# A change to a kernel

A Trainium2 kernel in Tile. Each change is traced through the code before it is run; then its result is given, and at the end why.

## The inputs

From the reference program:

~~~python
D_MODEL = 1024
BATCH = 1
SEQ = 256
DEPTH = 1
D_MIX = D_MODEL
D_ATT = D_MIX // 2
ATT_HEAD_DIM = 64
ATT_HEADS = D_ATT // ATT_HEAD_DIM
D_MLSTM = D_MIX - D_ATT
MLSTM_HEADS = 4
MLSTM_HEAD_DIM = D_MLSTM // MLSTM_HEADS
IN_WIDTH = 3 * D_ATT + 4 * D_MLSTM + 2 * MLSTM_HEADS
MOBA_BLOCK = 256
MOBA_TOPK = 3
MOBA_Q_CHUNK = 32
ROPE_THETA = 10000.0
MLSTM_CHUNK = 128
CONV_WIDTH = 4
N_GROUPS = 4
EXPERTS_PER_GROUP = 8
N_EXPERTS = N_GROUPS * EXPERTS_PER_GROUP
TOP_K_EXPERTS = 2
D_EXPERT = 512
MOE_BLOCK_ROWS = 256
NORM_EPS = 1e-6
NEG_INF = -1e30
kernel_name = "hymba_moba_mlstm_hmoe_layer"
_drawn_inputs = setup_inputs
def setup_inputs(seed: int = 0) -> dict:
    key = jax.random.key(seed)
    ks = jax.random.split(key, 24)
    def nrm(k, shape, scale):
        return jax.random.normal(k, shape, jnp.float32) * scale
    x = nrm(ks[0], (BATCH, SEQ, D_MODEL), 1.0)
    c = nrm(ks[1], (BATCH, D_MODEL), 1.0)
    positions = (jnp.arange(SEQ, dtype=jnp.int32)[None, :]
                 + jax.random.randint(ks[2], (BATCH, 1), 0, 1024, dtype=jnp.int32))
    w_ada = nrm(ks[3], (DEPTH, D_MODEL, 6 * D_MODEL), 0.5 * D_MODEL ** -0.5)
    b_ada = nrm(ks[4], (DEPTH, 6 * D_MODEL), 0.02)
    norm1_g = 1.0 + nrm(ks[5], (DEPTH, D_MODEL), 0.02)
    w_in = nrm(ks[6], (DEPTH, D_MODEL, IN_WIDTH), D_MODEL ** -0.5)
    b_gate = jnp.concatenate([
        nrm(ks[7], (DEPTH, MLSTM_HEADS), 0.1),
        jnp.linspace(3.0, 6.0, MLSTM_HEADS, dtype=jnp.float32)[None, :]
        + nrm(ks[8], (DEPTH, MLSTM_HEADS), 0.1)], axis=-1)
    conv_w = nrm(ks[9], (DEPTH, CONV_WIDTH, 2 * D_MLSTM), CONV_WIDTH ** -0.5)
    conv_b = nrm(ks[10], (DEPTH, 2 * D_MLSTM), 0.02)
    attn_out_g = 1.0 + nrm(ks[11], (DEPTH, D_ATT), 0.02)
    mlstm_out_g = 1.0 + nrm(ks[12], (DEPTH, D_MLSTM), 0.02)
    w_out = nrm(ks[13], (DEPTH, D_MIX, D_MODEL), D_MIX ** -0.5)
    norm2_g = 1.0 + nrm(ks[14], (DEPTH, D_MODEL), 0.02)
    w_rg = nrm(ks[15], (DEPTH, D_MODEL, N_GROUPS), D_MODEL ** -0.5)
    b_rg = nrm(ks[16], (DEPTH, N_GROUPS), 0.01)
    w_re = nrm(ks[17], (DEPTH, D_MODEL, N_EXPERTS), D_MODEL ** -0.5)
    b_re = nrm(ks[18], (DEPTH, N_EXPERTS), 0.01)
    w1 = nrm(ks[19], (DEPTH, N_EXPERTS, D_MODEL, D_EXPERT), D_MODEL ** -0.5)
    w3 = nrm(ks[20], (DEPTH, N_EXPERTS, D_MODEL, D_EXPERT), D_MODEL ** -0.5)
    w2 = nrm(ks[21], (DEPTH, N_EXPERTS, D_EXPERT, D_MODEL), D_EXPERT ** -0.5)
    norm_f_g = 1.0 + nrm(ks[22], (D_MODEL,), 0.02)
    return {"x": x, "c": c, "positions": positions, "w_ada": w_ada, "b_ada": b_ada,
            "norm1_g": norm1_g, "w_in": w_in, "b_gate": b_gate, "conv_w": conv_w,
            "conv_b": conv_b, "attn_out_g": attn_out_g, "mlstm_out_g": mlstm_out_g,
            "w_out": w_out, "norm2_g": norm2_g, "w_rg": w_rg, "b_rg": b_rg,
            "w_re": w_re, "b_re": b_re, "w1": w1, "w3": w3, "w2": w2, "norm_f_g": norm_f_g}
def setup_inputs(seed=0):
    import zlib
    import numpy as np
    out = dict(_drawn_inputs(seed))
    spreads = {}
    factors = {'norm1_g': 8.0,
     'conv_b': 26.945,
     'attn_out_g': 8.0,
     'mlstm_out_g': 8.0,
     'norm2_g': 5.484,
     'b_rg': 8.0,
     'b_re': 8.0,
     'norm_f_g': 8.139}
    for name, (base, spread) in spreads.items():
        noise = np.random.default_rng([zlib.crc32(name.encode()), seed]).standard_normal(out[name].shape)
        drawn = base * np.exp(spread * noise) if base else spread * noise
        out[name] = jnp.asarray(drawn.astype(out[name].dtype))
    for name, factor in factors.items():
        out[name] = (out[name] * factor).astype(out[name].dtype)
    return out
~~~

## The kernel

This version passes the check below. Parts that the changes do not touch are left out, as marked.

~~~python
import math
from contextlib import ExitStack
import concourse.bass as bass
import concourse.tile as tile
from concourse import mybir
from concourse.bass import ds
from concourse._compat import with_exitstack
F32 = mybir.dt.float32
F32R = mybir.dt.float32r
I32 = mybir.dt.int32
U32 = mybir.dt.uint32
AF = mybir.ActivationFunctionType
OP = mybir.AluOpType
AX = mybir.AxisListType
D = 1024
S = 256
# ... lines 17 to 19 left out
EPS = 1e-6
NEG = -1e30
OVQ = 4
# ... lines 23 to 34 stand in the diff
    tc: tile.TileContext,
    x: bass.AP,
# ... lines 37 to 40 left out
    wout: bass.AP,
    wexp: bass.AP,
# ... lines 43 to 49 stand in the diff
    ps = ctx.enter_context(tc.tile_pool(name="ps", bufs=1, space=bass.MemoryType.PSUM))
    def pacc(name):
        return ps.tile([128, 512], F32, name=name, tag="acc", bufs=4)
    def psm(name):
        return ps.tile([128, 512], F32, name=name, tag="sm", bufs=2)
    def pA(name):
        return ps.tile([128, 512], F32, name=name, tag="A", bufs=1)
    def pY(name):
        return ps.tile([128, 512], F32, name=name, tag="Y", bufs=1)
    def u2(name, shape=(128, 512), dt=F32):
        return wk.tile(list(shape), dt, name=name, tag="u2", bufs=6)
    def small(name, shape, dt=F32):
        return cst.tile(list(shape), dt, name=name)
    colt = small("colt", [128, 556])
    nc.sync.dma_start(colt, colp)
    xt = small("xt", [128, 2, D])
    post = small("post", [128, 2], I32)
    nc.scalar.dma_start(post, pos)
    rowt = colt[:, 480:556]
    c_col = colt[:, 0:8]
    n1g = colt[:, 8:16]
    n2g = colt[:, 16:24]
    gain = colt[:, 24:32]
    convb = colt[:, 32:40]
    convw = colt[:, 40:72].rearrange("p (i c) -> p i c", i=4)
    bada = colt[:, 72:120]
    wgate = colt[:, 120:184].rearrange("p (k n) -> p k n", k=8)
    wr = colt[:, 184:472].rearrange("p (k n) -> p k n", k=8)
# ... lines 78 to 84 stand in the diff
    order = []
    for m in range(4):
# ... lines 87 to 93 stand in the diff
    for e in range(0, NE, 4):
        order += [("e", 3 * (e + i) + j, h) for j in range(2) for h in range(2) for i in range(4)]
        order += [("e", 3 * (e + i) + 2, h) for h in range(2) for i in range(4)]
    chunks = {}
    nissued = [0]
    floating = set()
    def behind(i):
# ... lines 101 to 109 stand in the diff
    live = [0]
    keep = [KEEP]
    def issue():
        kind, j, h = order[nissued[0]][:3]
        part = order[nissued[0]][3:]
        if part == (1,):
            nissued[0] += 1
            behind(nc.sync.dma_start(chunks[kind, j, h][:, 1024:2048], srcs[kind][j, :, h * 2048 + 1024:(h + 1) * 2048]))
# ... lines 118 to 128 left out
        elif nissued[0] == len(order):
            for c, n in LAST:
                for key in order[-4:]:
                    src = srcs["e"][key[1], :, h * 2048:(h + 1) * 2048].rearrange("p (f n) -> p f n", f=4)
# ... lines 133 to 137 left out
    def free(n=1, hold=1):
        live[0] -= n
        keep[0] += hold
        fill()
# ... lines 142 to 144 left out
    def big(name, shape, dt=F32):
        live[0] += 1
        keep[0] -= 1
        assert live[0] <= SLOTS and keep[0] >= 0, (name, live, keep)
        return ringp.tile(list(shape), dt, name=name, tag="w", bufs=SLOTS)
# ... lines 150 to 155 left out
    whb = big("whb", [128, 4, 512], F32R)
    wlb = big("wlb", [128, 4, 512], F32R)
    nsplit = [0]
    parts = {}
    def split_to(n):
        while nsplit[0] < min(n, len(subs)):
            i = nsplit[0]
# ... lines 163 to 169 stand in the diff
                done()
            nsplit[0] += 1
    nused = [0]
    def take(kind, j, k):
        assert subs[nused[0]] == (kind, j, k)
        nused[0] += 1
        split_to(nused[0])
        return parts.pop((kind, j, k))
    def ahead():
        split_to(nused[0] + 3)
    cs = small("cs", [128, 8])
    A.activation(cs, c_col, AF.Silu)
    ident = small("ident", [128, 128])
    G.memset(ident, 0.0)
    G.affine_select(ident, ident, [[-1, 128]], OP.not_equal, 1.0, base=0, channel_multiplier=1)
    ones = small("ones", [128, 128])
    V.memset(ones, 1.0)
    gsel = small("gsel", [128, 8])
# ... lines 188 to 192 left out
    wg32 = misc[:, 1280:1536].rearrange("p (k n) -> p k n", k=8)
# ... lines 194 to 197 left out
    G.affine_select(us, ones, [[1, 128]], OP.is_gt, 0.0, base=0, channel_multiplier=-1)
# ... lines 199 to 203 left out
    G.iota(iot, [[1, CAP]], base=1, channel_multiplier=0, allow_small_or_imprecise_dtypes=True)
    ion32 = iot[:, 0:NE]
    ionf = small("ionf", [128, 8])
    G.iota(ionf, [[1, 8]], base=0, channel_multiplier=0, allow_small_or_imprecise_dtypes=True)
    vaug = wk.tile([128, 2, 4, 130], F32, name="vaug", tag="s4", bufs=2)
    V.memset(vaug[:, :, :, 128:130], 1.0)
    posf = small("posf", [128, 2])
    invf = rowt[:, 44:76]
    rt = u2("rt")
    ang, kq, sh_, ch_ = [rt[:, i * 64:(i + 1) * 64].rearrange("p (t f) -> p t f", t=2) for i in range(4)]
    c1 = 6.28125
# ... lines 215 to 241 stand in the diff
        q = small(name + "_q", [128, n])
        V.tensor_scalar(y.bitcast(I32), v.bitcast(I32), -0.5, 1597463007.0, op0=OP.mult, op1=OP.add)
        for _ in range(3):
            V.tensor_tensor(q, y, y, OP.mult)
            V.scalar_tensor_tensor(q, q, -0.5, v, op0=OP.mult, op1=OP.mult)
            V.scalar_tensor_tensor(y, q, 1.5, y, op0=OP.add, op1=OP.mult)
        return y
    def transpose2(src, kk, p):
        for j in range(2):
            for t in range(2):
                T.transpose(p[:, j * 256 + t * 128:j * 256 + t * 128 + 128],
                            src[:, t, (2 * kk + j) * 128:(2 * kk + j + 1) * 128], ident)
# ... lines 254 to 291 stand in the diff
    def mac1(j, k):
        if k == 0:
# ... lines 294 to 303 stand in the diff
            pend.append((j, nstep[0]))
    pend = []
    nstep = [0]
    def cols(wait=0, last=9):
        while pend and pend[0][1] + wait <= nstep[0] and pend[0][0] <= last:
            j = pend.pop(0)[0]
            ada_cols(j, rada[j])
    todo = [(j, k) for j in range(4, 10) for k in range(8)]
    def mac(n):
        nstep[0] += 1
        cols(CDEL, CLAST)
        for _ in range(n):
            if todo:
                mac1(*todo.pop(0))
    def ada_cols(j, r, pf=psm):
# ... lines 319 to 325 stand in the diff
        w = chunks["a", j, h].rearrange("p (k n) -> p k n", k=8)
# ... lines 327 to 344 stand in the diff
            for g in range(4):
                behind(T.matmul(p[32 * g:32 * g + 32, :], cs[:, 4 * kk + g:4 * kk + g + 1].to_broadcast([128, 32]),
                                wt("a", j, 4 * kk + g), start=kk == 0, stop=kk == 1))
            done()
        r = wk.tile([128, 512], F32, name=f"ada{j}", tag="aa", bufs=3)
        A.activation(r, p, AF.Copy)
        return r
    def ada_bcast(j, r, dst, pf=psm):
        p = pf("gbp")
        T.matmul(p, gsel[:, 0:1].to_broadcast([128, 128]), r, start=True, stop=False)
        for b in range(4):
            T.matmul(p[:, b * 128:(b + 1) * 128], bada[:, 4 * j + b:4 * j + b + 1].to_broadcast([128, 128]), ident,
                     start=False, stop=b == 3)
        A.activation(dst, p, AF.Copy)
    def row_bcast(c, dst, pf=psm):
        p = pf("gbp")
        for b in range(4):
            T.matmul(p[:, b * 128:(b + 1) * 128], c[:, b:b + 1].to_broadcast([128, 128]), ident,
                     start=True, stop=True)
        A.activation(dst, p, AF.Copy)
# ... lines 365 to 405 stand in the diff
        for c in range(4):
            o = p[c // 2][:, (c % 2) * 256:(c % 2 + 1) * 256]
            cc = slice(c * 128, (c + 1) * 128)
            T.matmul(o, wh[:, cc], hh[:, k], start=k == 0 and c % 2 == 0, stop=False)
            T.matmul(o, wh[:, cc], hl[:, k], start=False, stop=False)
            T.matmul(o, wl[:, cc], hh[:, k], start=False, stop=k == 7 and c % 2 == 1)
    pk = [pacc("pk0"), pacc("pk1")]
    pq = [pacc("pq0"), pacc("pq1")]
    pv = [pA("pv0"), pY("pv1")]
    for m in range(3):
        j, h = (m + 1) // 2, (m + 1) % 2
        mod_lo(2 * m)
        mod_lo(2 * m + 1)
# ... lines 419 to 454 stand in the diff
        b = u2("ropeb")
        bv = b.rearrange("p (h c f) -> p h c f", h=8, c=2)
        for c in range(2):
            V.tensor_tensor(bv[:, :, c], src[:, :, 1 - c],
                            sinb[:, t, c][:, None, :].to_broadcast([128, 8, 32]), OP.mult)
# ... lines 460 to 503 stand in the diff
        pf = pA("pf")
        T.matmul(pf[:, 0:4], uu[:, 0:128], nlf[:, 0], start=True, stop=True)
        T.matmul(pf[:, 4:8], ones, nlf[:, 0], start=True, stop=False)
        T.matmul(pf[:, 4:8], uu[:, 0:128], nlf[:, 1], start=False, stop=True)
        V.tensor_copy(nF, pf[:, 0:8].rearrange("p (t n) -> p t n", t=2))
        V.scalar_tensor_tensor(nrc, gt[:, :, 0:4], -1.0, nF, op0=OP.mult, op1=OP.subtract)
        pr = pY("pr")
        T.matmul(pr[0:4, 0:256], nlf[:, 0], uu, start=True, stop=False)
        T.matmul(pr[0:4, 128:256], nlf[:, 1], uu[:, 0:128], start=False, stop=False)
        T.matmul(pr[0:4, 0:128], gt[:, 0, 0:4], ident, start=False, stop=False)
# ... lines 514 to 521 stand in the diff
    pvt = {}
    def attn_s(h):
        p = psm("s_ps")
        b, o = h // 2, 64 * (h % 2)
        for t in range(2):
            T.matmul(p[:, t * 128:t * 128 + 128 * (t + 1)], qT[o:o + 64, b, t * 128:(t + 1) * 128],
                     kT[o:o + 64, b, 0:128 * (t + 1)], start=True, stop=True)
# ... lines 529 to 534 left out
        for t in range(2):
            A.activation(e[:, t * 128:t * 128 + 128 * (t + 1)], p[:, t * 128:t * 128 + 128 * (t + 1)], AF.Exp,
                         scale=0.125, bias=mx[:, h, t:t + 1], accum_out=rs[:, h, t:t + 1])
        att[h] = e
    def attn_t(h):
        e = att[h]
        p = pA("pt_ps")
        for b in range(3):
            T.transpose(p[:, b * 128:(b + 1) * 128], e[:, b * 128:(b + 1) * 128], ident)
        pt = u2("ptT", [128, 384])
        A.activation(pt, p[:, 0:384], AF.Copy)
        att[h] = pt
    def attn_pv(h):
        if h % 4 == 0:
            pvt[0] = pY("pv_ps")
        pt = att.pop(h)
        o = (h % 4) * 64
        p = pvt[0]
        vs = slice(h * 64, h * 64 + 64)
        T.matmul(p[:, o:o + 64], pt[:, 0:128], v_sb[:, 0, vs], start=True, stop=True)
        T.matmul(p[:, 256 + o:256 + o + 64], pt[:, 128:256], v_sb[:, 0, vs], start=True, stop=False)
        T.matmul(p[:, 256 + o:256 + o + 64], pt[:, 256:384], v_sb[:, 1, vs], start=False, stop=True)
# ... lines 557 to 570 stand in the diff
        y = rsqrt(ms.rearrange("p t h -> p (t h)"), "ar")
        V.tensor_tensor(rec, rec, y.rearrange("p (t h) -> p t h", t=2), OP.mult)
# ... lines 573 to 595 stand in the diff
        pm = pA("mb_ps")
        T.matmul(pm[:, 0:256], nsel[:, h], mr, start=True, stop=True)
        e = u2("ee", [128, 384])
        A.activation(e[:, 0:256], pm[:, 0:256], AF.Relu, bias=nrc[:, 0, h:h + 1])
        A.activation(e[:, 256:384], pm[:, 128:256], AF.Relu, bias=nrc[:, 1, h:h + 1])
        A.activation(e, e, AF.Exp, scale=-1.0)
        for b in (0, 2):
            G.affine_select(e[:, b * 128:b * 128 + 128], e[:, b * 128:b * 128 + 128], [[1, 128]], OP.is_ge, 0.0,
                            base=0, channel_multiplier=-1)
        SP[h] = e
    def ml_s(h):
        p = psm("ms_ps")
# ... lines 608 to 667 stand in the diff
        for j in range(2):
# ... lines 669 to 689 stand in the diff
    def ml_pv(h):
        sp = SP.pop(h)
        p = pY("mpv")
        T.matmul(p[:, 0:129], sp[:, 0:128], vaug[:, 0, h, 0:129], start=True, stop=True)
# ... lines 694 to 701 stand in the diff
        ahead()
        for t in range(2):
            tt = slice(t * 128, (t + 1) * 128)
# ... lines 705 to 748 stand in the diff
    def resid(n):
        ns = slice(n * 512, (n + 1) * 512)
        for t in range(2):
            y = u2("oy")
            V.tensor_tensor(y, pout[n][t], g1b[:, ns], OP.mult)
            V.tensor_tensor(xt[:, t, ns], xt[:, t, ns], y, OP.add)
            A.activation(u2("scr"), xt[:, t, ns], AF.Square, accum_out=ss2[:, t, n:n + 1])
    def x1_t(n):
        for kk in range(2 * n, 2 * n + 2):
            p = psm("x1p")
            transpose2(xt, kk, p)
            dst = x1T[:, 2 * kk:2 * kk + 2]
            src = p.rearrange("p (j n) -> p j n", j=2)
# ... lines 762 to 849 left out
    def gather(q, kk):
# ... lines 851 to 855 left out
        for k in range(4 * kk, 4 * kk + 4):
            src = p[:, (k % 4) * 128:(k % 4 + 1) * 128]
# ... lines 858 to 863 left out
    for kk in range(2):
# ... lines 865 to 875 left out
    V.tensor_scalar(w1_, ed, 1.0, None, op0=OP.add)
# ... lines 877 to 882 left out
    V.tensor_tensor(oh2, oh2, w2_[:, :, None].to_broadcast([128, 2, 8]), OP.mult)
    V.tensor_tensor(woh, oh1, oh2, OP.add)
    for t in range(2):
        V.tensor_tensor(wm[:, t].rearrange("p (g e) -> p g e", g=4), goh[:, t][:, :, None].to_broadcast([128, 4, 8]),
                        woh[:, t][:, None, :].to_broadcast([128, 4, 8]), OP.mult)
    wov = small("wov", [128, 2, NE])
    V.scalar_tensor_tensor(wov, posm, float(CAP), wm, op0=OP.is_gt, op1=OP.mult)
    cmax = small("cmax", [128, 1])
# ... lines 891 to 896 stand in the diff
    htb = u2("htb", [128, 2, 256])
    pwb = u2("pwb", [128, 2, 256])
    acc = [None] * 4
    def slotw(q):
        p = psm("pw_ps")
        for t in range(2):
            T.transpose(p[:, t * 128:(t + 1) * 128], gwb[:, q % 2, t], ident)
# ... lines 904 to 926 left out
        py = psm("f2")
# ... lines 928 to 944 left out
    def overflow():
# ... lines 946 to 955 left out
        with tc.If(n > CAP):
# ... lines 957 to 963 left out
            with tc.For_i(0, NE, 1) as ev:
# ... lines 965 to 968 left out
                for f in range(4):
                    p = pA("ov1")
                    for w_ in range(2):
                        for kh in range(2):
                            src = wexp[ds(ev * 3 + kh, 1)].rearrange("o p (k f w n) -> p (o k) f w n",
# ... lines 974 to 981 left out
                    src = wexp[ds(ev * 3 + 2, 1)].rearrange("o p (d f n) -> p (o d) f n", d=2, f=4)
# ... lines 983 to 1041 left out
    for i, (c0, n) in enumerate(cols_[1:]):
# ... lines 1043 to 1047 left out
    def finish(i):
        c0, n = cols_[i]
# ... lines 1050 to 1058 left out
    def scale(i):
        c0, n = cols_[i]
# ... lines 1061 to 1079 left out
    V.scalar_tensor_tensor(rf, tq, 1.5, rf, op0=OP.add, op1=OP.mult)
# ... lines 1081 to 1092 left out
def _layout(x, c, positions, w_ada, b_ada, norm1_g, w_in, b_gate, conv_w, conv_b, attn_out_g, mlstm_out_g,
# ... lines 1094 to 1103 left out
    wr = np.concatenate([a(w_re)[0], a(w_rg)[0]], axis=1)
    cols = [col(a(c)[0]), col(a(norm1_g)[0]), col(a(norm2_g)[0]),
            col(np.concatenate([a(attn_out_g)[0], a(mlstm_out_g)[0]])), col(a(conv_b)[0])]
# ... lines 1107 to 1133 left out
    arrays, args = {}, []
# ... lines 1135 to 1143 left out
~~~

## The check

Each version is built for the chip and then run in the instruction-level simulator with its race detector on. The run must end, and the outputs must be finite and agree with the reference within bounds. A version can fail by a data race, a semaphore race, a deadlock, NaN or inf, wrong values, a read of memory that it has not written, or a refusal by the build. The simulator fills memory that was never written with NaN and refuses most reads of bytes that still belong to an earlier tile. Tile gives a tile its slot at its first write; tiles of one tag take their slots in the order in which the code first writes them, while other ready work may be reordered; a deadlock over slots is found when the kernel is built.

## Change 1, to the kernel above

~~~diff
--- before.py
+++ after.py
@@ -23,12 +23,20 @@
 CDEL = 2
 LAST = [(0, 256), (256, 128), (384, 128)]
 CLAST = 7
-MLS = (0, 1, 2, 3)
-CT = (3, 5)
 PIN = 24
-MACS = (2, 2, 1, 0)
 SLOTS = 20
 KEEP = 8
+class InOrder:
+    def __init__(self, engine, keep):
+        self.engine, self.keep = engine, keep
+    def __getattr__(self, name):
+        f = getattr(self.engine, name)
+        def call(*args, **kw):
+            i = f(*args, **kw)
+            if hasattr(i, "ins"):
+                self.keep(i)
+            return i
+        return call
 @with_exitstack
 def tile_hybrid_layer(
     ctx: ExitStack,
@@ -43,7 +51,8 @@
     out: bass.AP,
 ):
     nc = tc.nc
-    V, A, G, T = nc.vector, nc.scalar, nc.gpsimd, nc.tensor
+    pinned = [False]
+    V, A, G, T = [InOrder(e, lambda i: P(i)) for e in (nc.vector, nc.scalar, nc.gpsimd, nc.tensor)]
     cst = ctx.enter_context(tc.tile_pool(name="cst", bufs=1))
     ringp = ctx.enter_context(tc.tile_pool(name="ring", bufs=1))
     wk = ctx.enter_context(tc.tile_pool(name="wk", bufs=1))
@@ -78,7 +87,7 @@
     nfc = colt[:, 472:480]
     srcs = {"a": wada, "i": win, "o": wout, "e": wexp}
     subs = [("i", j, 2 * m + k) for m in range(4) for j in (1, 0, 2) for k in range(2)]
-    subs += [("i", j, k) for j in (3, 4, 6, 5) for k in range(8)]
+    subs += [("i", j, k) for j in (3, 4, 5, 6) for k in range(8)]
     subs += [("o", j, 4 * h + k) for h in range(2) for j in range(2) for k in range(4)]
     def both(kind, j):
         return [(kind, j, 0), (kind, j, 1)]
@@ -87,7 +96,7 @@
         order += [("a", 2 + m // 2, m % 2)] + [("i", j, (m - 1) // 2, (m - 1) % 2) for j in (0, 2) if m > 1]
         order += [("a", m // 2, m % 2)] + [("i", j, m // 2, m % 2) for j in ((1, 0, 2), (1,), (1,), (1, 0, 2))[m]]
     ah = [("a", j, h) for j in range(4, 10) for h in range(2)]
-    ih = [("i", j, h) for j in (3, 4, 6, 5) for h in range(2)] + [("o", 0, 0), ("o", 1, 0)]
+    ih = [("i", j, h) for j in (3, 4, 5, 6) for h in range(2)] + [("o", 0, 0), ("o", 1, 0)]
     for a_, i_ in zip(ah, ih):
         order += [a_, i_]
     order += ah[len(ih):] + [("o", 0, 1), ("o", 1, 1)] + both("a", 10) + both("a", 11)
@@ -101,9 +110,9 @@
         ins = i.ins
         prev = next((x for x in reversed(nc.cur_bb.bb.instructions)
                      if x is not ins and x.engine == ins.engine and x.name not in floating), None)
-        tc.add_manual_dep(ins, prev.name, mybir.DependencyInfo(mybir.DependencyClass.NoSync,
-                                                               mybir.DependencyReason.DATA), reason="order")
-    pinned = [False]
+        if prev is not None:
+            tc.add_manual_dep(ins, prev.name, mybir.DependencyInfo(mybir.DependencyClass.NoSync,
+                                                                   mybir.DependencyReason.DATA), reason="order")
     def P(i):
         if pinned[0]:
             behind(i)
@@ -163,7 +172,7 @@
             kind, j, k = subs[i]
             hi, lo = whb[:, i % 4], wlb[:, i % 4]
             src = wt(kind, j, k)
-            P(A.activation(hi, src, AF.Copy))
+            A.activation(hi, src, AF.Copy)
             G.tensor_tensor(lo, src, hi.bitcast(F32), OP.subtract)
             parts[kind, j, k] = (hi, lo)
             if k % 4 == 3:
@@ -215,27 +224,27 @@
     c2 = 1.9350051879882812e-03
     c3 = 2 * math.pi - c1 - c2
     def rope_angles():
-        P(V.tensor_copy(posf, post))
-        for t in range(2):
-            P(V.tensor_scalar(ang[:, t], invf, posf[:, t:t + 1], None, op0=OP.mult))
-        P(V.tensor_scalar(kq, ang, 1.0 / (2 * math.pi), 12582912.0, op0=OP.mult, op1=OP.add))
-        P(V.tensor_scalar(kq, kq, -12582912.0, None, op0=OP.add))
+        V.tensor_copy(posf, post)
+        for t in range(2):
+            V.tensor_scalar(ang[:, t], invf, posf[:, t:t + 1], None, op0=OP.mult)
+        V.tensor_scalar(kq, ang, 1.0 / (2 * math.pi), 12582912.0, op0=OP.mult, op1=OP.add)
+        V.tensor_scalar(kq, kq, -12582912.0, None, op0=OP.add)
         for cc in (c1, c2, c3):
-            P(V.scalar_tensor_tensor(ang, kq, -cc, ang, op0=OP.mult, op1=OP.add))
-        P(V.tensor_scalar(ang, ang, 0.5, None, op0=OP.mult))
-        P(A.activation(sh_, ang, AF.Sin))
-        P(V.tensor_scalar(kq, ang, -1.0, None, op0=OP.mult))
-        P(V.tensor_tensor(kq, kq, ang, OP.max))
-        P(V.tensor_scalar(kq, kq, -1.0, math.pi / 2, op0=OP.mult, op1=OP.add))
-        P(A.activation(ch_, kq, AF.Sin))
+            V.scalar_tensor_tensor(ang, kq, -cc, ang, op0=OP.mult, op1=OP.add)
+        V.tensor_scalar(ang, ang, 0.5, None, op0=OP.mult)
+        A.activation(sh_, ang, AF.Sin)
+        V.tensor_scalar(kq, ang, -1.0, None, op0=OP.mult)
+        V.tensor_tensor(kq, kq, ang, OP.max)
+        V.tensor_scalar(kq, kq, -1.0, math.pi / 2, op0=OP.mult, op1=OP.add)
+        A.activation(ch_, kq, AF.Sin)
     cosb = misc[:, 640:704].rearrange("p (t f) -> p t f", t=2)
     sinb = misc[:, 1792:1920].rearrange("p (t c f) -> p t c f", t=2, c=2)
     def rope_tables():
-        P(V.tensor_tensor(cosb, sh_, sh_, OP.mult))
-        P(V.tensor_scalar(cosb, cosb, -2.0, 1.0, op0=OP.mult, op1=OP.add))
-        P(V.tensor_tensor(ch_, sh_, ch_, OP.mult))
-        P(V.tensor_scalar(sinb[:, :, 0], ch_, -2.0, None, op0=OP.mult))
-        P(V.tensor_scalar(sinb[:, :, 1], ch_, 2.0, None, op0=OP.mult))
+        V.tensor_tensor(cosb, sh_, sh_, OP.mult)
+        V.tensor_scalar(cosb, cosb, -2.0, 1.0, op0=OP.mult, op1=OP.add)
+        V.tensor_tensor(ch_, sh_, ch_, OP.mult)
+        V.tensor_scalar(sinb[:, :, 0], ch_, -2.0, None, op0=OP.mult)
+        V.tensor_scalar(sinb[:, :, 1], ch_, 2.0, None, op0=OP.mult)
     def rsqrt(v, name):
         n = v.shape[-1]
         y = small(name + "_y", [128, n])
@@ -254,38 +263,28 @@
     xT = big("xT", [128, 8, S])
     hh = big("hh", [128, 8, S], F32R)
     hl = big("hl", [128, 8, S], F32R)
+    ropd = big("ropd", [128, 2, D])
     pinned[0] = True
-    xps = [pacc(f"tp{kk}") for kk in range(4)]
-    for kk in range(4):
-        transpose2(xt, kk, xps[kk])
-    def x_evac(eng, kk):
-        dst, src = xT[:, 2 * kk:2 * kk + 2], xps[kk].rearrange("p (j n) -> p j n", j=2)
-        P(V.tensor_copy(dst, src) if eng is V else A.activation(dst, src, AF.Copy))
     ss1 = small("ss1", [128, 2])
     epsb = small("epsb", [128, 1])
     V.memset(epsb, EPS)
-    P(A.activation(ss1[:, 0:1], epsb, AF.Sqrt))
+    A.activation(ss1[:, 0:1], epsb, AF.Sqrt)
     for t in range(2):
-        P(A.activation(hl[:, 4 * t:4 * t + 4].rearrange("p k n -> p (k n)"), xt[:, t], AF.Square,
-                       accum_out=ss1[:, t:t + 1]))
+        A.activation(hl[:, 4 * t:4 * t + 4].rearrange("p k n -> p (k n)"), xt[:, t], AF.Square,
+                     accum_out=ss1[:, t:t + 1])
     v1 = small("v1", [128, 2])
     r1 = small("r1", [128, 2])
     q1 = small("q1", [128, 2])
-    rd = u2("rd", [128, 2, 128])
-    R1 = u2("R1", [128, 256])
-    behind(A.activation(q1, ss1, AF.Sqrt, scale=1.0 / D, bias=epsb))
-    def norm1_scale():
-        P(V.tensor_scalar(v1, ss1, 1.0 / D, EPS, op0=OP.mult, op1=OP.add))
-        P(V.reciprocal(r1, q1))
-        P(V.tensor_tensor(q1, r1, r1, OP.mult))
-        P(V.scalar_tensor_tensor(q1, q1, -0.5, v1, op0=OP.mult, op1=OP.mult))
-        P(V.scalar_tensor_tensor(r1, q1, 1.5, r1, op0=OP.add, op1=OP.mult))
-    def norm1_rows():
-        p = psm("rp")
-        for t in range(2):
-            P(A.activation(rd[:, t], ident, AF.Copy, scale=r1[:, t:t + 1]))
-            P(T.matmul(p[:, t * 128:(t + 1) * 128], ones, rd[:, t], start=True, stop=True))
-        P(A.activation(R1, p[:, 0:256], AF.Copy))
+    A.activation(q1, ss1, AF.Sqrt, scale=1.0 / D, bias=epsb)
+    V.tensor_scalar(v1, ss1, 1.0 / D, EPS, op0=OP.mult, op1=OP.add)
+    V.reciprocal(r1, q1)
+    V.tensor_tensor(q1, r1, r1, OP.mult)
+    V.scalar_tensor_tensor(q1, q1, -0.5, v1, op0=OP.mult, op1=OP.mult)
+    V.scalar_tensor_tensor(r1, q1, 1.5, r1, op0=OP.add, op1=OP.mult)
+    for c in range(2):
+        cc = slice(c * 512, (c + 1) * 512)
+        A.activation(ropd[:, 0, cc], xt[:, 0, cc], AF.Copy, scale=r1[:, 0:1])
+        V.tensor_scalar(ropd[:, 1, cc], xt[:, 1, cc], r1[:, 1:2], None, op0=OP.mult)
     modc = small("modc", [128, 48])
     macs = []
     rada = {}
@@ -294,10 +293,9 @@
             rada[j] = wk.tile([128, 512], F32, name=f"ada{j}", tag="aa", bufs=3)
         r, w = rada[j], wt("a", j, k)
         if k == 0:
-            i = V.tensor_scalar(r, w, cs[:, 0:1], None, op0=OP.mult)
+            V.tensor_scalar(r, w, cs[:, 0:1], None, op0=OP.mult)
         else:
-            i = V.scalar_tensor_tensor(r, w, cs[:, k:k + 1], r, op0=OP.mult, op1=OP.add)
-        behind(i)
+            V.scalar_tensor_tensor(r, w, cs[:, k:k + 1], r, op0=OP.mult, op1=OP.add)
         if k % 4 == 3:
             done()
         if k == 7:
@@ -319,7 +317,7 @@
         p = pf("modp")
         for b in range(4):
             T.matmul(p[:, b:b + 1], r[:, b * 128:(b + 1) * 128], ones[:, 0:1], start=True, stop=True)
-        i = V.tensor_tensor(modc[:, 4 * j:4 * j + 4], p[:, 0:4], bada[:, 4 * j:4 * j + 4], OP.add)
+        i = nc.vector.tensor_tensor(modc[:, 4 * j:4 * j + 4], p[:, 0:4], bada[:, 4 * j:4 * j + 4], OP.add)
         floating.add(i.ins.name)
     def ada_half(j, h):
         p = psm("adap")
@@ -327,18 +325,18 @@
         for kk in range(2):
             for g in range(4):
                 k = 4 * kk + g
-                P(T.matmul(p[32 * g:32 * g + 32, 0:256], cs[:, k:k + 1].to_broadcast([128, 32]), w[:, k],
-                           start=kk == 0, stop=kk == 1))
+                T.matmul(p[32 * g:32 * g + 32, 0:256], cs[:, k:k + 1].to_broadcast([128, 32]), w[:, k],
+                           start=kk == 0, stop=kk == 1)
         done()
         r = wk.tile([128, 256], F32, name="adah", tag="aa", bufs=3)
-        P(V.tensor_copy(r, p[:, 0:256]))
+        V.tensor_copy(r, p[:, 0:256])
         return j, h, p, r
     def ada_half_cols(half):
         j, h, p, r = half
         for b in range(2):
-            P(T.matmul(p[:, 256 + b:257 + b], r[:, b * 128:(b + 1) * 128], gsel[:, 0:1], start=True, stop=True))
+            T.matmul(p[:, 256 + b:257 + b], r[:, b * 128:(b + 1) * 128], gsel[:, 0:1], start=True, stop=True)
         c0 = 4 * j + 2 * h
-        P(V.tensor_tensor(modc[:, c0:c0 + 2], p[:, 256:258], bada[:, c0:c0 + 2], OP.add))
+        V.tensor_tensor(modc[:, c0:c0 + 2], p[:, 256:258], bada[:, c0:c0 + 2], OP.add)
     def ada_pe(j, pf):
         p = pf("adap")
         for kk in range(2):
@@ -365,41 +363,37 @@
     a1 = small("a1", [128, 8])
     def mod_a1(m):
         sl = slice(2 * m, 2 * m + 2)
-        P(V.scalar_tensor_tensor(a1[:, sl], modc[:, 8 + 2 * m:10 + 2 * m], 1.0, n1g[:, sl],
-                                 op0=OP.add, op1=OP.mult))
-    def mod_scale(m):
-        for k in range(2 * m, 2 * m + 2):
-            P(V.scalar_tensor_tensor(xT[:, k], xT[:, k], a1[:, k:k + 1], R1, op0=OP.mult, op1=OP.mult))
-    def mod_shift(m):
-        for k in range(2 * m, 2 * m + 2):
-            P(A.activation(hh[:, k], xT[:, k], AF.Identity, bias=modc[:, k:k + 1]))
-            P(A.activation(xT[:, k], xT[:, k], AF.Identity, bias=modc[:, k:k + 1]))
+        V.scalar_tensor_tensor(a1[:, sl], modc[:, 8 + 2 * m:10 + 2 * m], 1.0, n1g[:, sl],
+                                 op0=OP.add, op1=OP.mult)
+    xps = {}
+    def mod_t(m):
+        xps[m] = psm("xp")
+        transpose2(ropd, m, xps[m])
+    def mod(m):
+        for j in range(2):
+            k, src = 2 * m + j, xps[m][:, j * 256:(j + 1) * 256]
+            A.activation(hh[:, k], src, AF.Identity, scale=a1[:, k:k + 1], bias=modc[:, k:k + 1])
+            V.tensor_scalar(xT[:, k], src, a1[:, k:k + 1], modc[:, k:k + 1], op0=OP.mult, op1=OP.add)
     def mod_lo(k):
-        P(V.tensor_tensor(hl[:, k], xT[:, k], hh[:, k].bitcast(F32), OP.subtract))
+        V.tensor_tensor(hl[:, k], xT[:, k], hh[:, k].bitcast(F32), OP.subtract)
     G.memset(wg32, 0.0)
-    x_evac(V, 0)
-    x_evac(V, 1)
-    x_evac(A, 2)
-    x_evac(A, 3)
     half = ada_half(2, 0)
-    norm1_scale()
-    norm1_rows()
+    mod_t(0)
     ada_half_cols(half)
     mod_a1(0)
     half = ada_half(0, 0)
+    ada_half_cols(half)
+    mod(0)
     ahead()
-    mod_scale(0)
-    ada_half_cols(half)
-    mod_shift(0)
     def ip(p, j, k):
         wh, wl = take("i", j, k)
         ahead()
         ts = [(t, slice(t * 128, (t + 1) * 128)) for t in range(2)]
         for t, tt in ts:
-            P(T.matmul(p[t], hh[:, k, tt], wh, start=k == 0, stop=False))
-            P(T.matmul(p[t], hh[:, k, tt], wl, start=False, stop=False))
+            T.matmul(p[t], hh[:, k, tt], wh, start=k == 0, stop=False)
+            T.matmul(p[t], hh[:, k, tt], wl, start=False, stop=False)
         for t, tt in ts:
-            P(T.matmul(p[t], hl[:, k, tt], wh, start=False, stop=k == 7))
+            T.matmul(p[t], hl[:, k, tt], wh, start=False, stop=k == 7)
     def cvk(p, j, k):
         wh, wl = take("i", j, k)
         ahead()
@@ -419,36 +413,43 @@
         if m == 0:
             rope_angles()
             rope_tables()
-            P(V.tensor_copy(wg32[:, :, 0:8], wgate))
+            V.tensor_copy(wg32[:, :, 0:8], wgate)
         for n in range(6):
+            if n == 1:
+                mod_t(m + 1)
             if n == 2:
                 half = ada_half(2 + j, h)
+            if n == 3:
+                ada_half_cols(half)
+                mod_a1(m + 1)
             if n == 4:
-                ada_half_cols(half)
                 half = ada_half(j, h)
-                mod_a1(m + 1)
-                mod_scale(m + 1)
             if n == 5:
                 ada_half_cols(half)
+                mod(m + 1)
             ip((pk, pq, pv)[n // 2], (1, 0, 2)[n // 2], 2 * m + n % 2)
-        mod_shift(m + 1)
     mod_lo(6)
     mod_lo(7)
-    pinned[0] = False
     gt = small("gt", [128, 2, 8])
-    gp = psm("gp")
-    for kk in range(2):
-        for g in range(4):
-            T.matmul(gp[32 * g:32 * g + 32, 0:256], wg32[:, 4 * kk + g], xT[:, 4 * kk + g],
-                     start=kk == 0, stop=kk == 1)
     gr = u2("gr", [128, 256])
-    V.tensor_copy(gr, gp[:, 0:256])
-    ropd = big("ropd", [128, 2, D])
     k_r = ropd[:, :, 0:512]
     q_r = ropd[:, :, 512:1024]
     qkT = big("qkT", [128, 8, S])
     qT, kT = qkT[:, 0:4], qkT[:, 4:8]
     v_sb = wk.tile([128, 2, 512], F32, name="v_sb", tag="s4", bufs=2)
+    def gates_a():
+        gp = psm("gp")
+        for kk in range(2):
+            for g in range(4):
+                T.matmul(gp[32 * g:32 * g + 32, 0:256], wg32[:, 4 * kk + g], xT[:, 4 * kk + g],
+                         start=kk == 0, stop=kk == 1)
+        V.tensor_copy(gr, gp[:, 0:256])
+    def gates_b():
+        gp2 = psm("gp2")
+        for t in range(2):
+            T.matmul(gp2[:, t * 8:t * 8 + 8], gr[:, t * 128:(t + 1) * 128], gsel, start=True, stop=True)
+        V.tensor_tensor(gt, gp2[:, 0:16].rearrange("p (t n) -> p t n", t=2),
+                        rowt[:, None, 0:8].to_broadcast([128, 2, 8]), OP.add)
     def rope(p, dst, t):
         src = p.rearrange("p (h c f) -> p h c f", h=8, c=2)
         dv = dst[:, t].rearrange("p (h c f) -> p h c f", h=8, c=2)
@@ -460,44 +461,42 @@
             V.tensor_tensor(dv[:, :, c], src[:, :, c],
                             cosb[:, t][:, None, :].to_broadcast([128, 8, 32]), OP.mult)
         V.tensor_tensor(dst[:, t], dst[:, t], b, OP.add)
-    def qk_transpose(src, dst):
-        for t in range(2):
-            p = psm("qkt")
-            for b in range(4):
-                T.transpose(p[:, b * 128:(b + 1) * 128], src[:, t, b * 128:(b + 1) * 128], ident)
-            A.activation(dst[:, :, t * 128:(t + 1) * 128], p.rearrange("p (b n) -> p b n", b=4), AF.Copy)
-    for k in range(6, 8):
-        ip(pk, 1, k)
-        mac(2)
-    gp2 = psm("gp2")
-    for t in range(2):
-        T.matmul(gp2[:, t * 8:t * 8 + 8], gr[:, t * 128:(t + 1) * 128], gsel, start=True, stop=True)
-    V.tensor_tensor(gt, gp2[:, 0:16].rearrange("p (t n) -> p t n", t=2),
-                    rowt[:, None, 0:8].to_broadcast([128, 2, 8]), OP.add)
-    for t in range(2):
-        rope(pk[t], k_r, t)
+    def qk_transpose(src, dst, t):
+        p = psm("qkt")
+        for b in range(4):
+            T.transpose(p[:, b * 128:(b + 1) * 128], src[:, t, b * 128:(b + 1) * 128], ident)
+        A.activation(dst[:, :, t * 128:(t + 1) * 128], p.rearrange("p (b n) -> p b n", b=4), AF.Copy)
     nlf = small("nlf", [128, 2, 4])
     fneg = small("fneg", [128, 2, 4])
-    V.tensor_scalar(fneg, gt[:, :, 4:8], -1.0, None, op0=OP.mult)
-    V.tensor_tensor(nlf, gt[:, :, 4:8], fneg, OP.max)
-    A.activation(nlf, nlf, AF.Exp, scale=-1.0)
-    V.tensor_scalar(nlf, nlf, 1.0, None, op0=OP.add)
-    A.activation(nlf, nlf, AF.Ln)
-    V.scalar_tensor_tensor(nlf, gt[:, :, 4:8], 0.0, nlf, op0=OP.min, op1=OP.subtract)
-    V.tensor_scalar(nlf, nlf, -1.0, None, op0=OP.mult)
-    for k in range(6, 8):
-        ip(pq, 0, k)
-        mac(2)
-    qk_transpose(k_r, kT)
-    for t in range(2):
-        rope(pq[t], q_r, t)
-    for k in range(6, 8):
-        ip(pv, 2, k)
+    def forget():
+        V.tensor_scalar(fneg, gt[:, :, 4:8], -1.0, None, op0=OP.mult)
+        V.tensor_tensor(nlf, gt[:, :, 4:8], fneg, OP.max)
+        A.activation(nlf, nlf, AF.Exp, scale=-1.0)
+        V.tensor_scalar(nlf, nlf, 1.0, None, op0=OP.add)
+        A.activation(nlf, nlf, AF.Ln)
+        V.scalar_tensor_tensor(nlf, gt[:, :, 4:8], 0.0, nlf, op0=OP.min, op1=OP.subtract)
+        V.tensor_scalar(nlf, nlf, -1.0, None, op0=OP.mult)
+    ip(pk, 1, 6)
+    ip(pk, 1, 7)
+    gates_a()
+    rope(pk[0], k_r, 0)
+    ip(pq, 0, 6)
+    rope(pk[1], k_r, 1)
+    gates_b()
+    mac(2)
+    ip(pq, 0, 7)
+    forget()
+    qk_transpose(k_r, kT, 0)
+    mac(2)
+    ip(pv, 2, 6)
+    rope(pq[0], q_r, 0)
+    qk_transpose(k_r, kT, 1)
+    ip(pv, 2, 7)
+    rope(pq[1], q_r, 1)
     for t in range(2):
         A.activation(v_sb[:, t], pv[t], AF.Copy)
     free()
     cv = big("cv", [128, 8, S])
-    qk_transpose(q_r, qT)
     nF = small("nF", [128, 2, 4])
     nrc = small("nrc", [128, 2, 4])
     def gate_rows():
@@ -514,8 +513,6 @@
         T.matmul(pr[0:4, 128:256], gt[:, 1, 0:4], ident, start=False, stop=True)
         V.tensor_scalar(mrow, pr[0:4, 0:256], 0.0, None, op0=OP.max)
         V.tensor_tensor_scan(mr, mrow, mrow, 0.0, op0=OP.max, op1=OP.max)
-    free()
-    cat = big("cat", [128, 2, D])
     rs = small("rs", [128, 8, 2])
     mx = small("mx", [128, 8, 2])
     att = {}
@@ -557,14 +554,15 @@
     def attn_raw(g):
         p = pvt[0].rearrange("p (t n) -> p t n", t=2)
         A.activation(cat[:, :, g * 256:(g + 1) * 256], p, AF.Copy)
+    ms = small("ams", [128, 2, 8])
+    rec = small("arec", [128, 2, 8])
+    def attn_sq(t):
+        if t == 0:
+            V.reciprocal(rec, rs.rearrange("p h t -> p t h"))
+        sq = u2("sq")
+        A.activation(sq, cat[:, t, 0:512], AF.Square)
+        V.tensor_reduce(ms[:, t], sq.rearrange("p (h f) -> p h f", h=8), AX.X, OP.add)
     def attn_fin():
-        ms = small("ams", [128, 2, 8])
-        rec = small("arec", [128, 2, 8])
-        V.reciprocal(rec, rs.rearrange("p h t -> p t h"))
-        for t in range(2):
-            sq = u2("sq")
-            A.activation(sq, cat[:, t, 0:512], AF.Square)
-            V.tensor_reduce(ms[:, t], sq.rearrange("p (h f) -> p h f", h=8), AX.X, OP.add)
         V.tensor_tensor(ms, ms, rec, OP.mult)
         V.tensor_tensor(ms, ms, rec, OP.mult)
         V.tensor_scalar(ms, ms, 1.0 / 64, EPS, op0=OP.mult, op1=OP.add)
@@ -573,23 +571,19 @@
         for t in range(2):
             d = cat[:, t, 0:512].rearrange("p (h f) -> p h f", h=8)
             V.tensor_tensor(d, d, rec[:, t][:, :, None].to_broadcast([128, 8, 64]), OP.mult)
-    def conv(p, j):
-        for c in range(4):
-            ch = (j - 3) * 4 + c
-            u = p[c // 2][:, (c % 2) * 256:(c % 2 + 1) * 256]
-            A.activation(cv[:, ch], u, AF.Identity, scale=convw[:, 3, ch:ch + 1], bias=convb[:, ch:ch + 1])
-        for c in range(4):
-            ch = (j - 3) * 4 + c
-            u = p[c // 2][:, (c % 2) * 256:(c % 2 + 1) * 256]
-            for s_ in range(1, 4):
-                V.scalar_tensor_tensor(cv[:, ch, s_:], u[:, 0:S - s_], convw[:, 3 - s_, ch:ch + 1],
-                                       cv[:, ch, s_:], op0=OP.mult, op1=OP.add)
+    def conv(p, j, c):
+        ch = (j - 3) * 4 + c
+        u = p[c // 2][:, (c % 2) * 256:(c % 2 + 1) * 256]
+        A.activation(cv[:, ch], u, AF.Identity, scale=convw[:, 3, ch:ch + 1], bias=convb[:, ch:ch + 1])
+        for s_ in range(1, 4):
+            V.scalar_tensor_tensor(cv[:, ch, s_:], u[:, 0:S - s_], convw[:, 3 - s_, ch:ch + 1],
+                                   cv[:, ch, s_:], op0=OP.mult, op1=OP.add)
     em = small("em", [128, 2, 4])
     def em_cols():
         pmc = pY("pmc")
         for t in range(2):
             T.transpose(pmc[:, t * 4:t * 4 + 4], mr[:, t * 128:(t + 1) * 128], ident[0:4, 0:4])
-        behind(V.tensor_tensor(em, nF, pmc[:, 0:8].rearrange("p (t n) -> p t n", t=2), OP.subtract))
+        V.tensor_tensor(em, nF, pmc[:, 0:8].rearrange("p (t n) -> p t n", t=2), OP.subtract)
         A.activation(em, em, AF.Exp)
     SP = {}
     def ml_e(h):
@@ -608,60 +602,6 @@
         T.matmul(p[:, 0:256], cv[:, 4 + h, 0:128], cv[:, h, :], start=True, stop=True)
         T.matmul(p[:, 256:384], cv[:, 4 + h, 128:256], cv[:, h, 128:256], start=True, stop=True)
         V.scalar_tensor_tensor(SP[h], p[:, 0:384], 128.0 ** -0.5, SP[h], op0=OP.mult, op1=OP.mult)
-    g1b = wk.tile([128, D], F32, name="g1b", tag="g1b")
-    side = [lambda: attn_s(0), lambda: attn_s(1)]
-    def t_then_s(h):
-        attn_t(h)
-        if h + 2 < 8:
-            attn_s(h + 2)
-    def pv_then_fin(h):
-        attn_pv(h)
-        if h % 4 == 3:
-            attn_raw(h // 4)
-        if h == 7:
-            attn_fin()
-    for h in range(8):
-        side.append(lambda h=h: t_then_s(h))
-        side.append(lambda h=h: pv_then_fin(h))
-    def step():
-        if side:
-            side.pop(0)()
-    gate_rows()
-    pc = [pacc("pc0"), pacc("pc1")]
-    for k in range(8):
-        cvk(pc, 3, k)
-        step()
-        mac(MACS[0])
-    conv(pc, 3)
-    step()
-    cols()
-    row_bcast(modc[:, 16:20], g1b[:, 0:512])
-    pc = [pacc("pc0"), pacc("pc1")]
-    for k in range(8):
-        cvk(pc, 4, k)
-        step()
-        mac(MACS[1])
-    conv(pc, 4)
-    while side:
-        step()
-    free()
-    cols(last=5)
-    row_bcast(modc[:, 20:24], g1b[:, 512:1024])
-    A.activation(cv[:, 0:4], cv[:, 0:4], AF.Silu)
-    A.activation(cv[:, 4:8], cv[:, 4:8], AF.Silu)
-    po = [pacc("po0"), pacc("po1")]
-    em_cols()
-    for k in range(8):
-        ip(po, 6, k)
-        if k % 2 == 0:
-            ml_e(k // 2)
-        mac(MACS[2])
-    free()
-    for t in range(2):
-        A.activation(cat[:, t, 512:1024], po[t], AF.Tanh, scale=0.5)
-        G.tensor_scalar(cat[:, t, 512:1024], cat[:, t, 512:1024], 0.5, 0.5, op0=OP.mult, op1=OP.add)
-    ch_hi = big("cath", [128, 8, S], F32R)
-    ch_lo = big("catl", [128, 8, S], F32R)
     def cat_t(kk):
         p = psm("ct")
         transpose2(cat, kk, p)
@@ -669,21 +609,66 @@
             k = 2 * kk + j
             src = p[:, j * 256:(j + 1) * 256]
             A.activation(ch_hi[:, k], src, AF.Copy, scale=gain[:, k:k + 1])
-        for j in range(2):
-            k = 2 * kk + j
-            src = p[:, j * 256:(j + 1) * 256]
             V.scalar_tensor_tensor(ch_lo[:, k], src, gain[:, k:k + 1], ch_hi[:, k].bitcast(F32),
                                    op0=OP.mult, op1=OP.subtract)
+    g1b = wk.tile([128, D], F32, name="g1b", tag="g1b")
+    pc = [pacc("pc0"), pacc("pc1")]
+    pc4 = [pacc("pc40"), pacc("pc41")]
+    def attn(n):
+        if n < 8:
+            attn_s(n)
+        if 2 <= n < 10:
+            attn_t(n - 2)
+        if 3 <= n < 11:
+            attn_pv(n - 3)
+            if (n - 3) % 4 == 3:
+                attn_raw((n - 3) // 4)
+    for k in range(8):
+        cvk(pc, 3, k)
+        if k == 0:
+            for t in range(2):
+                qk_transpose(q_r, qT, t)
+            free()
+            cat = big("cat", [128, 2, D])
+        if k == 1:
+            gate_rows()
+        if k > 1:
+            attn(k - 2)
+        mac(1)
+    for k in range(8):
+        cvk(pc4, 4, k)
+        if k < 5:
+            attn(6 + k)
+        if k == 2:
+            free()
+        if k < 4:
+            conv(pc, 3, k)
+        if k == 4:
+            em_cols()
+        if k > 3:
+            ml_e(k - 4)
+        if k in (5, 6):
+            attn_sq(k - 5)
+        if k == 7:
+            attn_fin()
+        mac(1)
+    free()
+    ch_hi = big("cath", [128, 8, S], F32R)
+    ch_lo = big("catl", [128, 8, S], F32R)
     pvm = [pacc("pvm0"), pacc("pvm1")]
     for k in range(8):
         ip(pvm, 5, k)
-        if k in MLS:
-            ml_s(MLS.index(k))
-        if k in CT:
-            cat_t(CT.index(k))
-        mac(MACS[3])
-    free(1, 1)
-    free(2, 0)
+        if k < 4:
+            conv(pc4, 4, k)
+        if k in (1, 2):
+            cat_t(k - 1)
+        if k == 3:
+            row_bcast(modc[:, 16:20], g1b[:, 0:512])
+            A.activation(cv[:, 0:4], cv[:, 0:4], AF.Silu)
+            A.activation(cv[:, 4:8], cv[:, 4:8], AF.Silu)
+        if k > 4:
+            ml_s(k - 5)
+        mac(1 + k // 4)
     for t in range(2):
         A.activation(vaug[:, t, :, 0:128], pvm[t].rearrange("p (h f) -> p h f", h=4), AF.Copy)
     nsb = wk.tile([128, 4, 2, 130], F32, name="nsb", tag="s4", bufs=2)
@@ -694,8 +679,49 @@
         T.matmul(p[:, 256:385], sp[:, 128:256], vaug[:, 0, h, 0:129], start=True, stop=False)
         T.matmul(p[:, 256:385], sp[:, 256:384], vaug[:, 1, h, 0:129], start=False, stop=True)
         A.activation(nsb[:, h, :, 0:129], p.rearrange("p (t n) -> p t n", t=2)[:, :, 0:129], AF.Copy)
-    for h in range(4):
-        ml_pv(h)
+    mms = small("mms", [128, 4, 2])
+    den = small("den", [128, 4, 2])
+    dneg = small("dneg", [128, 4, 2])
+    def ml_sq(t):
+        sqm = u2("sqm")
+        sqv = sqm.rearrange("p (h f) -> p h f", h=4)
+        A.activation(sqv, nsb[:, :, t, 0:128], AF.Square)
+        V.tensor_reduce(mms[:, :, t], sqv, AX.X, OP.add)
+    def ml_den():
+        V.tensor_scalar(dneg, nsb[:, :, :, 128], -1.0, None, op0=OP.mult)
+        V.tensor_tensor(den, nsb[:, :, :, 128], dneg, OP.max)
+        V.tensor_tensor(den, den, em.rearrange("p t h -> p h t"), OP.max)
+        V.reciprocal(den, den)
+    def ml_norm():
+        V.tensor_tensor(mms, mms, den, OP.mult)
+        V.tensor_tensor(mms, mms, den, OP.mult)
+        V.tensor_scalar(mms, mms, 1.0 / 128, EPS, op0=OP.mult, op1=OP.add)
+        ym = rsqrt(mms.rearrange("p h t -> p (h t)"), "rm")
+        V.scalar_tensor_tensor(den, den, 0.5, ym.rearrange("p (h t) -> p h t", h=4), op0=OP.mult, op1=OP.mult)
+    def ml_scale(t):
+        V.tensor_tensor(nsb[:, :, t, 0:128], nsb[:, :, t, 0:128],
+                        den[:, :, t][:, :, None].to_broadcast([128, 4, 128]), OP.mult)
+    po = [pacc("po0"), pacc("po1")]
+    for k in range(8):
+        ip(po, 6, k)
+        if k == 0:
+            ml_s(3)
+        if k == 1:
+            row_bcast(modc[:, 20:24], g1b[:, 512:1024])
+        if 1 <= k < 5:
+            ml_pv(k - 1)
+        if k == 5:
+            ml_den()
+            ml_sq(0)
+        if k == 6:
+            ml_sq(1)
+            ml_norm()
+        if k == 7:
+            ml_scale(0)
+            ml_scale(1)
+        mac(1)
+    free(1, 1)
+    free(2, 0)
     pout = [[pacc("op00"), pacc("op01")], [pacc("op10"), pacc("op11")]]
     def op_k(n, k):
         wh, wl = take("o", n, k)
@@ -705,44 +731,40 @@
             T.matmul(pout[n][t], ch_hi[:, k, tt], wh, start=k == 0, stop=False)
             T.matmul(pout[n][t], ch_hi[:, k, tt], wl, start=False, stop=False)
             T.matmul(pout[n][t], ch_lo[:, k, tt], wh, start=False, stop=k == 7)
-    cols()
-    mms = small("mms", [128, 4, 2])
-    den = small("den", [128, 4, 2])
-    dneg = small("dneg", [128, 4, 2])
-    V.tensor_scalar(dneg, nsb[:, :, :, 128], -1.0, None, op0=OP.mult)
-    V.tensor_tensor(den, nsb[:, :, :, 128], dneg, OP.max)
-    V.tensor_tensor(den, den, em.rearrange("p t h -> p h t"), OP.max)
-    V.reciprocal(den, den)
-    for t in range(2):
-        sqm = u2("sqm")
-        sqv = sqm.rearrange("p (h f) -> p h f", h=4)
-        A.activation(sqv, nsb[:, :, t, 0:128], AF.Square)
-        V.tensor_reduce(mms[:, :, t], sqv, AX.X, OP.add)
-    V.tensor_tensor(mms, mms, den, OP.mult)
-    V.tensor_tensor(mms, mms, den, OP.mult)
-    V.tensor_scalar(mms, mms, 1.0 / 128, EPS, op0=OP.mult, op1=OP.add)
-    ym = rsqrt(mms.rearrange("p h t -> p (h t)"), "rm")
-    V.tensor_tensor(den, den, ym.rearrange("p (h t) -> p h t", h=4), OP.mult)
-    for h in range(4):
-        for t in range(2):
-            o = cat[:, t, 512 + h * 128:512 + (h + 1) * 128]
-            V.scalar_tensor_tensor(o, nsb[:, h, t, 0:128], den[:, h, t:t + 1], o, op0=OP.mult, op1=OP.mult)
+    def gate(t):
+        A.activation(cat[:, t, 512:1024], po[t], AF.Tanh, scale=0.5)
+        g = cat[:, t, 512:1024].rearrange("p (h f) -> p h f", h=4)
+        V.scalar_tensor_tensor(g, g, 1.0, nsb[:, :, t, 0:128], op0=OP.add, op1=OP.mult)
     a2 = small("a2", [128, 8])
-    V.scalar_tensor_tensor(a2, modc[:, 32:40], 1.0, n2g, op0=OP.add, op1=OP.mult)
     s2 = modc[:, 24:32]
     wrs = small("wrs", [128, 8, 36])
-    V.tensor_tensor(wrs, wr, a2[:, :, None].to_broadcast([128, 8, 36]), OP.mult)
-    for k in range(4):
-        op_k(0, k)
-    for k in range(4):
-        op_k(1, k)
+    def router_consts():
+        V.scalar_tensor_tensor(a2, modc[:, 32:40], 1.0, n2g, op0=OP.add, op1=OP.mult)
+        V.tensor_tensor(wrs, wr, a2[:, :, None].to_broadcast([128, 8, 36]), OP.mult)
+    op_k(0, 0)
+    for t in range(2):
+        gate(t)
+    op_k(0, 1)
+    mac(2)
+    op_k(0, 2)
+    mac(2)
+    op_k(0, 3)
+    cat_t(2)
+    mac(2)
+    op_k(1, 0)
+    cat_t(3)
+    mac(2)
+    op_k(1, 1)
+    cols()
+    assert not todo and not pend
+    op_k(1, 2)
+    op_k(1, 3)
+    router_consts()
     pcr = pA("pcr")
     for k in range(8):
         T.matmul(pcr[:, 0:36], s2[:, k:k + 1].to_broadcast([128, 128]), wr[:, k], start=k == 0, stop=k == 7)
     lgb = small("lgb", [128, 36])
     V.tensor_tensor(lgb, pcr[:, 0:36], rowt[:, 8:44], OP.add)
-    cat_t(2)
-    cat_t(3)
     free()
     x1T = big("x1T", [128, 8, S])
     ss2 = small("ss2", [128, 2, 2])
@@ -891,6 +913,7 @@
     V.tensor_reduce(cmax, pp[:, 64:96], AX.X, OP.max)
     cmaxi = small("cmaxi", [128, 1], I32)
     V.tensor_copy(cmaxi, cmax)
+    pinned[0] = False
     ysb = [wk.tile([128, D], F32, name=f"ysb{i}", tag="s4", bufs=2) for i in range(2)]
     sab = u2("sab", [128, 2, 256])
     acb = u2("acb", [128, 2, 256])
~~~

### Trace

1. Inventory, in diff order.
   - The constants `MLS`, `CT` and `MACS` go. `InOrder` wraps V, A, G and T and calls `P` on each returned instruction.
   - Weight order becomes 3,4,5,6 in both `subs` and `ih`. `behind` accepts a missing predecessor. `P(...)` wrappers are dropped.
   - `ropd` (ring tag "w") moves ahead of norm1 and holds x·r1. `rd`, `R1` and the four `tp` PSUM tiles go. `mod_t` and `mod` use `psm` tiles.
   - `gates_a`, `gates_b`, `forget` and per-t `qk_transpose` are interleaved with `ip`.
   - `attn`, `conv(p, j, c)`, `em_cols`, `ml_e`, `cat_t`, `ml_s`, `ml_pv` and the new `ml_*` helpers are spread over four eight-step loops. `cat` is created at k == 0.
   - The gate formula changes to (tanh+1) times a halved factor. `pinned[0] = False` moves to just after `cmaxi`.

2. Wrapper. Is `P` bound when first called? The lambda looks it up late, and the first printed wrapped call, `A.activation(cs, ...)`, comes after `def P`. Before `pinned[0] = True` it does nothing. `nc.vector.tensor_tensor(modc...)` bypasses the wrapper and its name enters `floating`, so no later instruction chains to it. `ada_pe` keeps `behind(T.matmul(...))`, so under pinning the same edge is added twice to the same earlier instruction. That points backwards and makes no cycle.

3. With every engine in trace order, can a first write wait on a later reader? Start with tag "sm", 2 slots. Prologue: `ada_half(2,0)` takes one and `mod_t(0)` the second; `ada_half_cols` frees the first, `ada_half(0,0)` takes it and its cols free it; `mod(0)` reads xp. In the m loop xp lives n=1..5, the first half n=2..3, the second n=4..5. The maximum is 2. Later users (`s_ps`, `ms_ps`, `ct`, `gbp`, `modp`) are read inside their own call. No wait points forward.

4. Tag "acc", 4 slots: pk and pq fill it. pc0 needs pk, read by `rope(pk[...])` before the loop; pc40/41 need pq, also read there. pvm needs pc, and `conv(pc, 3, k)` finishes at k=3 of the second loop. po needs pc4, finished at k=3 of the pvm loop. op00/op01 need pvm, copied to `vaug` before the po loop. op10/op11 need po: `gate(t)` precedes `op_k(1, 0)`. Closed.

5. Tags "A" and "Y", one slot each. `pv_ps` is taken at n=3 and released by `attn_raw(0)` at n=6; again n=7 to n=10, second loop k=4. `em_cols` runs at k=4 after `attn(10)`, so `pmc` follows. `gate_rows` at k=1 precedes `attn(0)` at k=2. `mb_ps` starts at k=4, after `attn_t(7)` at k=3. `mpv` is evacuated per head.

6. Tag "u2", 6 slots. If the left-out line of `attn_s` takes one u2 tile, `attn(n)` touches e(n-2), e(n-1), e(n), pt(n-3), pt(n-2): at most five. In the second loop four `ee` tiles plus one `sq` also make five. `sqm` at po k=5 comes after all `SP` are consumed. Tag "s4": `nsb` needs `v_sb`, last read by `attn_pv(7)`. `vaug` stays live through `ml_pv(3)`. Two slots suffice.

7. Ring accounting. Up to qkT the number of `big` calls is the same as before, `ropd` only being earlier. Then free/cv, free/cat, free (k==2), free, cath/catl: the same balance as the old sequence, so the assert in `big` sees the same final values. Does each `free` follow a real last use? xT: `gates_a`. ropd: q transposes at k=0. qkT: `attn_s(7)` at second-loop k=1, free at k=2. The next free follows `ml_e(3)`, as the old one did. cv: `ml_s(3)` at po k=0; hh and hl: the po loop; free after it. All hold.

8. Weight order against `take`: m=3 needs (1,6),(1,7),(0,6),(0,7),(2,6),(2,7), which the calls issue. Then cvk 3, cvk 4, ip 5, ip 6, matching `subs`. The op_k calls take (0,0..3) then (1,0..3).

9. `mac` count against `assert not todo and not pend`: 4 + 8 + 8 + (4·1+4·2) + 8 + 8 = 48, and `todo` has 6·8 = 48. `cols()` with wait 0 and last 9 drains j=8 and 9. Tag "aa", 3 slots: j=8 starts at step 33 while 7 is pending, and 7 leaves one `mac` call later; at most 8 and 9 remain. Chunks: at pvm end 8 "a" halves are used and 6 "i" chunks; at po end 10 and 8. The alternating order serves this, so no chunk is left far behind.

10. Is `modc` written before each read? j=4 ends at step 8 (first loop k=3); `row_bcast` 16:20 is at pvm k=3. j=5 ends at step 16; its read is po k=1. j=6,7 end by step 32 and feed `s2` at `pcr`. j=8,9 are done by `cols()` before `router_consts`. `mod_a1(m+1)` follows the scale half at n=3, and the shift half precedes `mod` at n=5.

11. Norm1 values. `transpose2(ropd, m, ...)` puts feature block 2m+j, token t at j*256+t*128; `mod` slices j*256:(j+1)*256 accordingly. Both c halves of both t are written. `hh` and `xT` may round differently, but `hl = xT - hh` restores xT. A and V read the same xp bank: a collision? The Trainium skill's PSUM page says ScalarE and VectorE reads on one bank and quadrant collide; Tile's bank tracking serializes them, here and in `cat_t` and `conv`.

12. Gate algebra. `den` = 1/max, then den·0.5·ym; `ml_scale` multiplies nsb; `gate` gives (tanh(x/2)+1)·nsb·den·0.5·ym, which is sigmoid times the normalised value. `ml_den` at po k=5 follows `ml_pv(3)` at k=4. `cat` columns 512 up are written by tanh before the in-place V operation, and `cat_t(2)` follows both `gate` calls. `attn_sq` at k=5 follows `attn_raw(1)` at k=4; `cat_t(0)` follows `attn_fin`. Silu at pvm k=3 follows `conv(pc4, 4, 3)`.

13. V raw chains: VectorE read-after-write between two consecutive ops is unsafe with no semaphore between them, by the Trainium skill's VectorE page. The added edges are NoSync, but Tile still derives data edges separately, so `r1`, `q1` and `den` keep theirs. Later pinned lines, 762 to 849 among them, are left out; their slot use in strict order cannot be checked.

14. Weighing: no fault follows from the printed lines. The riskiest new access is `op10` reusing po's banks under strict order, closed by `gate(t)` before `op_k(1, 0)`. Residual risk sits in the unseen pinned region and the doubled edge. The forecast is a pass.

Verdict before the run: it passes the check (chance of passing: 77 in 100).

### Result

The version passed the check.

## Why change 1 passed

A near version read memory that it had not written, or went out of bounds:

~~~text
RuntimeError: Attempt to read data for sbuf tensor modc_157 (id: 43) accessed memory that's partially uninitialized
~~~

From that version to this one:

~~~diff
--- before.py
+++ after.py
@@ -484,9 +484,9 @@
     rope(pk[1], k_r, 1)
     gates_b()
-    mac(1)
+    mac(2)
     ip(pq, 0, 7)
     forget()
     qk_transpose(k_r, kT, 0)
-    mac(1)
+    mac(2)
     ip(pv, 2, 6)
     rope(pq[0], q_r, 0)
@@ -669,5 +669,5 @@
         if k > 4:
             ml_s(k - 5)
-        mac(1)
+        mac(1 + k // 4)
     for t in range(2):
         A.activation(vaug[:, t, :, 0:128], pvm[t].rearrange("p (h f) -> p h f", h=4), AF.Copy)
@@ -757,4 +757,5 @@
     op_k(1, 1)
     cols()
+    assert not todo and not pend
     op_k(1, 2)
     op_k(1, 3)
~~~

The easiest place to break was the count of `mac` work. `todo` holds 6·8 = 48 pieces for j = 4 to 9, and `ada_cols` writes `modc[:, 4 * j:4 * j + 4]` only once a j has finished all 8.

The passing version issues 4 + 8 + 8 + 12 + 8 + 8 = 48. Here 4 comes from the two `mac(2)` calls around `ip(pq, 0, 7)`, and 12 from `mac(1 + k // 4)`. `cols()` then drains j = 8 and 9 before `router_consts()`.

The near version issues 2 + 8 + 8 + 8 + 8 + 8 = 42. Six pieces of j = 9 never run, so `rada[9]` is never completed and `modc[:, 36:40]` is never written. Its `cols()` has only j = 8 to drain. `router_consts` reads `modc[:, 32:40]`, which matches "partially uninitialized" on `modc_157`. The message names no instruction, so that read is the likely one: the earlier reads, 16:24 and the `ada_half` columns, are already written at 42 pieces.

The deciding rule comes from the code and the message: every column must be written before it is read. In the passing version `assert not todo and not pend` only checks the count; the extra `mac` pieces supply it.

On a chip. No chip run of this version is shown, and a pass in the simulator leaves that open.

The trace in hindsight. Steps 9 and 10 decided it: 48 pieces against 48, with j = 8 and 9 drained before `router_consts`. A recount agrees.

Step 6 is false at "four `ee` tiles plus one `sq` also make five". `sq` is taken at k = 5 and 6, when two and three `ee` tiles exist, so that peak is four. The first count of five stands as an upper bound, on an assumed u2 tile in left-out lines.

Step 7 leaned on left-out `fill` lines for the ring balance, and step 13 named unseen pinned lines. The pass settles, for build and simulator, that neither those nor the doubled edge of step 2 deadlocks.

To carry over. When background work is spread by per-step counts over rearranged loops, add up the pieces issued before the final drain, compare with the queue's length, and check that the last columns are written before their first reader.
